# A change to a kernel

A Trainium2 kernel in Tile. Each change is traced through the code before it is run; then its result is given, and at the end why.

## The inputs

From the reference program:

~~~python
D_MODEL = 1024
BATCH = 1
SEQ = 512
DEPTH = 2
GRID_W = 64
CTX_LEN = 256
SSD_HEAD_DIM = 64
SSD_INNER = D_MODEL
SSD_HEADS = SSD_INNER // SSD_HEAD_DIM
SSD_GROUPS = 4
SSD_STATE = 128
SSD_GN = SSD_GROUPS * SSD_STATE
SSD_CONV_W = 5
SSD_CONV_DIM = SSD_INNER + 2 * SSD_GN
SSD_CHUNK = 128
NA_HEAD_DIM = 64
NA_WIDTH = D_MODEL // 2
NA_HEADS = NA_WIDTH // NA_HEAD_DIM
NA_WIN_ROWS = 8
NA_WIN_COLS = 16
DIFF_SUB_DIM = 64
DIFF_HEADS = D_MODEL // (2 * DIFF_SUB_DIM)
Q_BLOCK = 128
ROPE_BASE = 10000.0
D_FF = ((8 * D_MODEL // 3 + 255) // 256) * 256
FFN_CONV_W = 3
ALPHA = (2.0 * DEPTH) ** 0.25
BETA = (8.0 * DEPTH) ** -0.25
LN_EPS = 1e-5
RMS_EPS = 1e-5
N_EVEN = (DEPTH + 1) // 2
N_ODD = DEPTH // 2
HYB_SPLITS = [SSD_INNER, SSD_INNER + SSD_CONV_DIM, SSD_INNER + SSD_CONV_DIM + 2 * SSD_HEADS, SSD_INNER + SSD_CONV_DIM + 2 * SSD_HEADS + NA_WIDTH, SSD_INNER + SSD_CONV_DIM + 2 * SSD_HEADS + 2 * NA_WIDTH]
HYB_OUT = SSD_INNER + NA_WIDTH
~~~

The reference program's inputs, by name, type and shape:

~~~text
x: float32 [1, 512, 1024]
c: float32 [1, 1024]
ctx: float32 [1, 256, 1024]
c_ctx: float32 [1024]
ada_w: float32 [2, 1024, 6144]
ada_b: float32 [2, 6144]
ln1_g: float32 [2, 1024]
ln1_b: float32 [2, 1024]
ln2_g: float32 [2, 1024]
ln2_b: float32 [2, 1024]
ffn_w_up: float32 [2, 1024, 5632]
ffn_conv_w: float32 [2, 3, 5632]
ffn_conv_b: float32 [2, 5632]
ffn_w_down: float32 [2, 2816, 1024]
hyb_w_in: float32 [1, 1024, 4640]
ssd_conv_w: float32 [1, 5, 2048]
ssd_conv_b: float32 [1, 2048]
ssd_a_log: float32 [1, 2, 16]
ssd_dt_bias: float32 [1, 2, 16]
ssd_d: float32 [1, 2, 16]
ssd_norm_w: float32 [1, 1024]
na_rpb: float32 [1, 8, 15, 31]
hyb_w_out: float32 [1, 1536, 1024]
diff_w_in: float32 [1, 1024, 3072]
diff_lambda: float32 [1, 4, 64]
diff_subln_w: float32 [1, 128]
diff_w_out: float32 [1, 1024, 1024]
~~~

## The kernel

This version passes the check below. Parts that the changes do not touch are left out, as marked.

~~~python
# ... lines 1 to 5 stand in the diff
from concourse import mybir
F32 = mybir.dt.float32
F32R = mybir.dt.float32r
I32 = mybir.dt.int32
AF = mybir.ActivationFunctionType
OP = mybir.AluOpType
AX = mybir.AxisListType.X
PSUM = bass.MemoryType.PSUM
DRAM = bass.MemoryType.DRAM
RIGHT = "right"
D = 1024
NX = 512
NCX = 256
NT = NX + NCX
KC = 8
GW = 64
D_FF = 2816
NF = D_FF // 128
H = 16
NEG = -1.0e30
ALPHA = (2.0 * 2) ** 0.25
LN_EPS = 1e-5
RMS_EPS = 1e-5
# ... lines 29 to 34 stand in the diff
    enter = st.enter_context
    dbg = dbg or {}
    def bcast(name, off, n, parts=128):
        t = T[name]
        return bass.AP(tensor=t.tensor, offset=t.offset + off, ap=[[0, parts], [1, n]])
    def dump(name, src):
        if name in dbg:
            nc.sync.dma_start(dbg[name], src)
    cst = enter(tc.tile_pool(name="cst", bufs=1))
    blk = enter(tc.tile_pool(name="blk", bufs=18))
    rawp = enter(tc.tile_pool(name="rawp", bufs=2))
    arp = enter(tc.tile_pool(name="arp", bufs=2))
    wf = enter(tc.tile_pool(name="wf", bufs=8))
    drp = enter(tc.tile_pool(name="drp", bufs=1, space=DRAM))
    pmm = enter(tc.tile_pool(name="pmm", bufs=3, space=PSUM))
    def load_c(name, shape, eng=None):
        t = cst.tile(shape, F32, name="c_" + name)
        (eng or nc.gpsimd).dma_start(t, T[name])
        return t
    cond0 = load_c("cond", [128, KC, 2], nc.sync)
    cond = cst.tile([128, KC, 32], F32, name="condp")
# ... lines 56 to 58 left out
    adab = load_c("ada_b", [128, 2, 6, KC], nc.scalar)
# ... lines 60 to 65 left out
    ident, trif, trib, ones = (cons[:, i] for i in range(4))
    modT, biased = {}, set()
    scrM = drp.tile([2, 6, 2, 4, 2, 128], F32, name="scrM")
    W = (wf, "w")
    wring = [W]
    wcount = [0]
    def wchunk(src, shape, gate=None):
        n = int(np.prod(shape))
        wp, tag = wring[wcount[0] % len(wring)]
        wcount[0] += 1
        hi = wp.tile([128, 1024], F32R, name="whi", tag=tag)
        lo = wp.tile([128, 1024], F32R, name="wlo", tag=tag)
        raw = rawp.tile([128, 1024], F32, name="raw", tag="raw")
        nc.sync.dma_start(raw[:, :n], src)
        if gate is not None:
            nc.gpsimd.tensor_tensor(raw, raw, gate, op=OP.mult)
        nc.scalar.activation(hi[:, :n], raw[:, :n], AF.Copy)
        nc.vector.tensor_tensor(lo[:, :n], raw[:, :n], hi[:, :n].bitcast(F32), op=OP.subtract)
        return [t[:, :n].rearrange("p (a b) -> p a b", a=shape[0]) for t in (hi, lo)]
# ... lines 85 to 95 stand in the diff
                    nc.tensor.matmul(ps[32 * j:32 * j + 32, 0:128], cond[:, k2 + i, :], raw[:, i, 128 * j:128 * j + 128],
                                     start=(k2 + i == 0), stop=(k2 + i == KC - 1))
            if k2 < KC - 2:
                yield
        AB = raw[:, 0, 0:128]
        nc.scalar.copy(AB, ps[:, 0:128])
# ... lines 102 to 119 stand in the diff
            biased.add((l, w))
            nc.vector.tensor_tensor(t, t, adab[:, l, w].unsqueeze(1).to_broadcast([128, 2, KC]), op=OP.add)
        return t
    def mod_params(l, which):
        sh, sc = modv(l, 3 * which), modv(l, 3 * which + 1)
        nc.vector.tensor_scalar(sc, sc, 1.0, None, op0=OP.add)
        return sc, sh
    def fold_ln(l, which, sc, sh):
        g, b = lnp[:, l, which, 0, :], lnp[:, l, which, 1, :]
        for s in range(2):
            t = cst.tile([128, KC], F32, name=f"fl{l}{which}{s}")
# ... lines 131 to 133 left out
    def gate_rows(l, which, s, psp, pool, name, tag):
        m = modv(l, 3 * which + 2)
        G = pool.tile([128, D], F32, name=name, tag=name)
        for hf in range(2):
            ps = psp.tile([128, 512], F32, name="gps", tag=tag)
            for q in range(4):
                dg = pool.tile([128, 128], F32, name="gdg", tag="dsq", bufs=2)
# ... lines 141 to 149 left out
    def alloc_u():
        ux = [blk.tile([128, 2, 512], F32R, name="ux", tag="b") for _ in range(KC)]
        uc = [blk.tile([128, 2, 2, 256], F32R, name="uc", tag="b") for _ in range(KC // 2)]
        return ux, uc
# ... lines 154 to 157 left out
    def u_x(u, kc, hl):
        return u[0][kc][:, hl, :]
    def u_c(u, kc, hl):
        return u[1][kc // 2][:, kc % 2, hl, :]
    PASS = ((0, 0), (0, 1), (1, 0))
# ... lines 163 to 165 left out
        for kc in range(KC):
# ... lines 167 to 169 left out
    def ct_x(ps, w, u, parts=1):
# ... lines 171 to 175 left out
    def tc_mm(ps, w, u, tt):
        n = len(PASS) * KC
        i = 0
        for kc in range(KC):
            for wi, ui in PASS:
                nc.tensor.matmul(ps, u_dst(u, kc, ui, tt), w[kc // 4][wi][:, kc % 4], start=(i == 0), stop=(i == n - 1))
                i += 1
    def evac(y, ps, G, hf, tmp, bs, eng):
        t = tmp.tile([128, 512], F32, name="ev", bufs=2)
        nc.vector.tensor_tensor(t, ps, G[:, 512 * hf:512 * hf + 512], op=OP.mult)
        yh = y[:, 512 * hf:512 * hf + 512]
        eng.tensor_tensor(yh, yh, t, op=OP.add)
        if bs is not None:
            nc.vector.bn_stats(bs[:, hf], yh)
    def add_ps(y, ps, hf, bs):
        yh = y[:, 512 * hf:512 * hf + 512]
        nc.vector.tensor_tensor(yh, yh, ps, op=OP.add)
        if bs is not None:
            nc.vector.bn_stats(bs[:, hf], yh)
    def new_stats(tmp):
        return tmp.tile([128, 2, 6], F32, name="bs", bufs=4)
# ... lines 197 to 202 left out
    def ln_to_u(y, bs, tt, u, sc, sh, tmp, psp, tag, utag="uf", ubufs=2):
        mu, rs = mu_rs(bs, tmp)
        nb = tmp.tile([128, 1], F32, name="nb", bufs=4)
        nc.vector.scalar_tensor_tensor(nb, mu, -1.0, rs, op0=OP.mult, op1=OP.mult)
        s = 0 if tt < 4 else 1
        for kg in range(2):
            ys = y[:, 512 * kg:512 * kg + 512]
            nc.vector.tensor_scalar(ys, ys, mu, rs, op0=OP.subtract, op1=OP.mult)
            tp = psp.tile([128, 4, 128], F32, name="lntp", tag=tag)
            for q in range(4):
                kc = 4 * kg + q
                nc.tensor.transpose(tp[:, q], y[:, 128 * kc:128 * kc + 128], ident)
            uf = tmp.tile([128, 4, 128], F32, name="uf", tag=utag, bufs=ubufs)
            for q in range(4):
                kc = 4 * kg + q
                scq, shq = sc[:, s, kc:kc + 1], sh[:, s, kc:kc + 1]
                nc.scalar.activation(u_dst(u, kc, 0, tt), tp[:, q], AF.Identity, bias=shq, scale=scq)
                if q % 2 == 0:
                    nc.scalar.activation(uf[:, q], tp[:, q], AF.Identity, bias=shq, scale=scq)
                else:
                    nc.vector.tensor_scalar(uf[:, q], tp[:, q], scq, shq, op0=OP.mult, op1=OP.add)
                eng = nc.gpsimd if q % 2 == 0 else nc.vector
                eng.tensor_tensor(u_dst(u, kc, 1, tt), uf[:, q], u_dst(u, kc, 0, tt).bitcast(F32), op=OP.subtract)
    def affine(y, gb):
        for c in range(0, D, 256):
            for t, op in zip(gb, (OP.mult, OP.add)):
                nc.gpsimd.tensor_tensor(y[:, c:c + 256], y[:, c:c + 256], t[:, c:c + 256], op=op)
    def gb_rows(l, which, pool, tag=None, bufs=None):
        out = []
        for i, nm in enumerate(("ln_g", "ln_b")):
            t = pool.tile([128, D], F32, name=f"gb{i}", tag=tag or f"gb{i}", bufs=bufs)
            nc.gpsimd.dma_start(t, bcast(nm, (l * 2 + which) * D, D))
            out.append(t)
        return out
    hyb = ExitStack()
    pss = hyb.enter_context(tc.tile_pool(name="pss", bufs=3, space=PSUM))
    pna = hyb.enter_context(tc.tile_pool(name="pna", bufs=2, space=PSUM))
    rr = cst.tile([128, 6], F32, name="rr")
    u = alloc_u()
    sc0 = cst.tile([128, 2, KC], F32, name="sc00")
    sh0 = cst.tile([128, 2, KC], F32, name="sh00")
# ... lines 244 to 278 stand in the diff
    sp = s1.enter_context(tc.tile_pool(name="sp", bufs=1))
    s2 = ExitStack()
    np_ = s2.enter_context(tc.tile_pool(name="np", bufs=1, side=RIGHT))
    sh6 = [128, 6, 32]
    dsum = sp.tile([128, 16], F32, name="dsum")
    dt = sp.tile(sh6, F32, name="dt")
    a = sp.tile(sh6, F32, name="a")
    acs = sp.tile(sh6, F32, name="acs")
    sd = sp.tile(sh6, F32, name="sd")
    cd = sp.tile(sh6, F32, name="cd")
    wst = sp.tile(sh6, F32, name="wst")
# ... lines 290 to 299 left out
    def dt_dense():
# ... lines 301 to 304 left out
        dtc.append(blk.tile([32, NT], F32, name="dtc", tag="b"))
        nc.scalar.copy(dtc[0][:, 0:512], dps[0:32])
        nc.scalar.copy(dtc[0][:, 512:768], dpc[0:32, 0:256])
    def time_steps():
        tp = pss.tile([128, 6, 32], F32, name="dtp", tag="ax")
        for tt in range(6):
# ... lines 311 to 313 left out
        nc.vector.tensor_tensor(v, tp, dtb.unsqueeze(1).to_broadcast(sh6), op=OP.add)
        nc.vector.scalar_tensor_tensor(e, v, -1.0, v, op0=OP.mult, op1=OP.max)
        nc.scalar.activation(e, e, AF.Exp, scale=-1.0)
# ... lines 317 to 356 left out
        nc.vector.tensor_scalar(acs, acs, -1.0, None, op0=OP.mult)
        nc.vector.tensor_tensor(dsum, dsk[:, 0], dsk[:, 1], op=OP.add)
    def conv5(ci, src, n, dst):
        nc.scalar.activation(dst, src, AF.Identity, bias=scw[:, ci, 5:6], scale=scw[:, ci, 2:3])
        for tap in (0, 1, 3, 4):
            d = tap - 2
# ... lines 363 to 387 stand in the diff
            for i in range(2):
                for j in range(2):
                    tt = 2 * t2 + i
                    nc.tensor.transpose(p[:, i, 128 * j:128 * j + 128], X[j][:, 128 * tt:128 * tt + 128], ident)
# ... lines 392 to 408 stand in the diff
        hs = slice(4 * g, 4 * g + 4)
        Bt = sp.tile([128, 6, 128], F32, name="Bt", bufs=1)
        for c0, cn in ((0, 4), (4, 2)):
            p = pss.tile([128, 4, 128], F32, name="btp", tag="ax")
            for c in range(cn):
                nc.tensor.transpose(p[:, c], Bc[:, 128 * (c0 + c):128 * (c0 + c) + 128], ident)
            nc.scalar.copy(Bt[:, c0:c0 + cn], p[:, 0:cn])
# ... lines 416 to 422 stand in the diff
        def scaled(c, w, name, eng):
            xd = sp.tile([128, 2, 4, 64], F32, name=name, tag="f2", bufs=4)
            eng.tensor_tensor(xd, xs[c].rearrange("p (h q) -> p h q", q=64).unsqueeze(1).to_broadcast(b4),
                              w[:, c, :, hs].unsqueeze(3).to_broadcast(b4), op=OP.mult)
            return xd
        xw = {}
        for k in range(5):
            for c in (FO[k], BO[k]):
                if c not in xw:
                    xw[c] = scaled(c, wsg, "xw", nc.gpsimd)
            p = pss.tile([128, 2, 256], F32, name="Sps", tag="ax")
# ... lines 434 to 438 left out
            else:
                nc.gpsimd.tensor_tensor(PV[k], PV[k - 1], cdk[:, k, :, hs].unsqueeze(3).to_broadcast(b4), op=OP.mult)
                nc.vector.tensor_tensor(pv, pv, p, op=OP.add)
            yield
        for c in (4, 5, 0, 1, 2, 3):
            E = blk.tile([128, 2, 4, 128], F32, name="E", tag="b")
            base = scr[g, c].rearrange("d h l -> (d h l)")
            nc.gpsimd.dma_start(E.rearrange("p d h l -> p (d h l)"), base.unsqueeze(0).to_broadcast([128, 1024]))
            nc.gpsimd.affine_select(out=E[:, 0], in_=E[:, 0], pattern=[[0, 4], [1, 128]], compare_op=OP.is_ge,
                                    fill=NEG, base=0, channel_multiplier=-1)
            nc.gpsimd.affine_select(out=E[:, 1], in_=E[:, 1], pattern=[[0, 4], [-1, 128]], compare_op=OP.is_ge,
                                    fill=NEG, base=0, channel_multiplier=1)
            for d in range(2):
# ... lines 452 to 461 stand in the diff
            ds_ = [d for d, k in ((0, kf), (1, kb)) if k > 0]
            for d in ds_:
                k = (kf, kb)[d]
                nc.tensor.matmul(op_[:, d], Cc[:, 128 * c:128 * c + 128], PV[k - 1][:, d].rearrange("p h q -> p (h q)"), start=True, stop=True)
            d0, d1 = ds_[0], ds_[-1] + 1
            nc.vector.tensor_tensor(t1[:, d0:d1], op_[:, d0:d1].rearrange("p d (h q) -> p d h q", q=64),
                                    sdg[:, c, d0:d1, hs].unsqueeze(3).to_broadcast([128, d1 - d0, 4, 64]), op=OP.mult)
            xD = sp.tile([128, 4, 64], F32, name="xD", tag="xD", bufs=2)
            nc.gpsimd.tensor_tensor(xD, xs[c].rearrange("p (h q) -> p h q", q=64),
# ... lines 471 to 481 stand in the diff
            nc.gpsimd.dma_start(scrY[c, :, 256 * g:256 * g + 256], yf)
            nc.scalar.activation(t1[:, 0].rearrange("p h q -> p (h q)"), yf, AF.Square, accum_out=ssq[:, c, g:g + 1])
            yield
    def cbm(t, o=0):
        return t[:, o:o + 512].rearrange("p (cb r c) -> p r cb c", cb=8, r=8)
    def nat(t):
        return t.rearrange("p (r cb c) -> p r cb c", cb=8, r=8)
    def dense_na(p):
        q = np_.tile([128, NT], F32, name="q", bufs=2)
        k = np_.tile([128, NT], F32, name="k", bufs=2)
        v = np_.tile([128, NT], F32, name="v")
        for i, (dst, sc_) in enumerate(((q, 0.125), (k, 1.0), (v, 1.0))):
            w = wchunk(T["w_qkv"][p, i], (KC, 128))
            px = pmm.tile([128, 512], F32, name="px", tag="mm")
            ct_x(px, w, u)
            pc = pmm.tile([128, 512], F32, name="pc", tag="mm")
            ct_c(pc[:, 0:256], w, u)
# ... lines 499 to 506 stand in the diff
        Ss = []
        for e in range(2):
            hp = slice(64 * e, 64 * e + 64)
            S = pool[0].tile([128, 512], F32, name="S", tag=pool[1])
            o = 0
            for k0, m in segs:
                nc.tensor.matmul(S[:, o:o + m], q[hp, qo:qo + 128], k[hp, k0:k0 + m], start=True, stop=True)
                o += m
            if bias is not None:
                m = segs[0][1]
                nc.vector.tensor_tensor(S[:, 0:m], S[:, 0:m], bias[:, e, 256 - m:256], op=OP.add)
            P = np_.tile([128, 512], F32, name="P", bufs=2)
            nm = np_.tile([128, 2], F32, name="nm", bufs=4)
            nc.vector.tensor_reduce(nm[:, 0:1], S[:, 0:n], axis=AX, op=OP.max, negate=True)
            nc.scalar.activation(P[:, 0:n], S[:, 0:n], AF.Exp, bias=nm[:, 0:1], accum_out=nm[:, 1:2])
            nc.vector.reciprocal(nm[:, 1:2], nm[:, 1:2])
            nc.vector.tensor_scalar(P[:, 0:n], P[:, 0:n], nm[:, 1:2], None, op0=OP.mult)
            PT = S.rearrange("p (c q) -> p c q", q=128)
            o = 0
            for i, c in enumerate(chunks):
                m = toks[c][1]
                nc.tensor.transpose(PT[0:m, i], P[:, o:o + m], ident)
                o += m
            Pt = np_.tile([128, 4, 128], F32, name="Pt", bufs=2)
            i = 0
            while i < len(chunks):
                m = toks[chunks[i]][1]
                j = i
                while j < len(chunks) and toks[chunks[j]][1] == m:
                    j += 1
                nc.any.tensor_copy(Pt[0:m, i:j], PT[0:m, i:j])
                i = j
            Ss.append((S, Pt))
        av = Ss[0][0][:, 0:128]
        for e in range(2):
            hp = slice(64 * e, 64 * e + 64)
            for i, c in enumerate(chunks):
                m = toks[c][1]
                nc.tensor.matmul(av[hp], V[0:m, c, hp], Ss[e][1][0:m, i], start=(i == 0), stop=(i == len(chunks) - 1))
        out(av)
    def na_pair(p, q, k, v, pools):
        V = np_.tile([128, 7, 128], F32, name="V")
        for grp in ((1, 2, 3, 5), (6, 0, 4)):
            tp = pna.tile([128, 4, 128], F32, name="vtp", tag="na")
            for i, c in enumerate(grp):
                o, n = toks[c]
                nc.tensor.transpose(tp[0:n, i], v[:, o:o + n], ident)
            for i, c in enumerate(grp):
                n = toks[c][1]
                nc.scalar.copy(V[0:n, c], tp[0:n, i])
        yield
        att = np_.tile([128, NT], F32, name="att")
        anat = att[:, 0:512].rearrange("p (r cb c) -> p cb r c", cb=8, r=8)
        for b in range(4):
            chunks, k0, nl = NA_BLOCKS[b]
            bt = np_.tile([128, 2, 256], F32, name="bt", bufs=1)
            nc.sync.dma_start(bt, T["na_bias"][p, b])
            na_unit(q, k, V, 128 * b, [(k0, nl), (512, 256)], chunks + (5, 6), bt,
                    lambda av: nc.scalar.copy(anat[:, 2 * b:2 * b + 2], av.rearrange("p (cb r c) -> p cb r c", cb=2, r=8)),
                    pools[b % len(pools)])
            yield
        for t in range(2):
            na_unit(q, k, V, 512 + 128 * t, [(512, 256)], (5, 6), None,
                    lambda av: nc.scalar.copy(att[:, 512 + 128 * t:640 + 128 * t], av), pools[t % len(pools)])
# ... lines 571 to 598 stand in the diff
    nc.vector.tensor_reduce(ssr, ssq, axis=AX, op=OP.add)
    nc.vector.tensor_scalar(ssr, ssr, 1.0 / D, RMS_EPS, op0=OP.mult, op1=OP.add)
    nc.vector.tensor_copy(rr, rsqrt_(ssr, sp))
# ... lines 602 to 622 stand in the diff
                nc.tensor.transpose(tp[:, q], yr[:, 512 * kg + 128 * q:512 * kg + 128 * q + 128], ident)
# ... lines 624 to 677 stand in the diff
        n = NT if with_ctx else NX
        sR = ExitStack()
        fR = sR.enter_context(tc.tile_pool(name=f"fR{l}", bufs=1, side=RIGHT))
        acts = {}
        def conv3(ci, src, m, dst):
            f = fcw[:, l, ci]
            nc.scalar.activation(dst, src, AF.Identity, bias=f[:, 3:4], scale=f[:, 1:2])
            for tap in (0, 2):
                d = tap - 1
                lo, hi_ = max(0, -d), m - max(0, d)
                nc.vector.scalar_tensor_tensor(dst[:, lo:hi_], src[:, lo + d:hi_ + d], f[:, tap:tap + 1], dst[:, lo:hi_],
                                               op0=OP.mult, op1=OP.add)
        def up(j, parts):
            hv = []
            if with_ctx:
                pc = pmm.tile([128, 2, 256], F32, name="fpc", tag="mm")
            for i in range(2):
                w = wchunk(T["w_up"][l, j, i], (KC, 128))
                px = pmm.tile([128, 512], F32, name="fpx", tag="mm")
# ... lines 697 to 706 left out
            if not with_ctx or j % 6 < 4:
                at_ = fR.tile([128, 2, n], F32R, name="fact", bufs=4 if with_ctx else 6)
            else:
                at_ = six.tile([128, 2, n], F32R, name="fact", tag="six")
# ... lines 711 to 713 left out
        def down(gs):
# ... lines 715 to 718 left out
            for tt in range(n // 128):
                bs = new_stats(fL) if tail else None
                for hf in range(2):
                    ps = pd.tile([128, 512], F32, name="pdn", tag="ax")
# ... lines 723 to 752 left out
        fL = sL.enter_context(tc.tile_pool(name=f"fL{l}", bufs=1))
        pd = sL.enter_context(tc.tile_pool(name=f"pd{l}", bufs=3, space=PSUM))
        pt = sL.enter_context(tc.tile_pool(name=f"pt{l}", bufs=2, space=PSUM))
        G = [gate_rows(l, 1, s, pd, fL, f"G{s}", "ax") for s in range(2 if with_ctx else 1)]
# ... lines 757 to 784 left out
    def d_v(hp):
        w = wrows(T["w_dv"][hp], 2, (4, 256))
        V = six.tile([128, 6, 256], F32, name="dV", tag="six")
        for tt in range(6):
# ... lines 789 to 793 left out
        for _ in range(n):
            v = next(gen)
        return v
    V = take(d_v(0), 6)
# ... lines 798 to 803 left out
    dp = s7.enter_context(tc.tile_pool(name="dp", bufs=1))
# ... lines 805 to 821 left out
        raw = dp.tile([128, NX], F32, name="qraw", tag="qraw", bufs=2)
        nc.scalar.activation(raw, px, AF.Copy, scale=scale)
# ... lines 824 to 837 left out
        pc = pmm.tile([128, 512], F32, name="dpc", tag="mm")
# ... lines 839 to 858 left out
        for tt in range(4):
# ... lines 860 to 904 left out
        acts = []
# ... lines 906 to 920 left out
    def d_out(hs, acts, last=False):
        ws = [wchunk(T["w_do"][h], (1, 1024), G) for h in hs]
        n = 3 * len(hs)
        for tt in range(4):
            bs = new_stats(dp) if last else None
            for hf in range(2):
                ps = pmm.tile([128, 512], F32, name="dpo", tag="mm")
# ... lines 928 to 938 left out
    G = gate_rows(1, 0, 0, pmm, dp, "G", "mm")
    obs = []
    for h in range(8):
# ... lines 942 to 949 left out
        if h % 2 == 1:
            V = Vn
# ... lines 952 to 958 left out
    gb = gb_rows(1, 0, blk, "b")
# ... lines 960 to 963 left out
    for tt in range(4):
# ... lines 965 to 995 left out
def _na_bias(rpb):
    out = np.full((8, 4, 128, 256), NEG, np.float32)
    qi = np.arange(128)
    for b in range(4):
        _, k0, nl = NA_BLOCKS[b]
        qt = 128 * b + qi
        kt = k0 + np.arange(nl)
# ... lines 1003 to 1011 left out
def prep(inp):
    f = {k: np.asarray(v) for k, v in inp.items()}
    A = {}
# ... lines 1015 to 1032 left out
    A["sublnw"] = f["diff_subln_w"][0].reshape(128, 1)
    A["a_log"] = f["ssd_a_log"][0]
    A["dt_bias"] = f["ssd_dt_bias"][0]
    A["ssd_d"] = f["ssd_d"][0]
    A["lam"] = f["diff_lambda"][0]
    A["na_bias"] = _na_bias(f["na_rpb"][0]).reshape(4, 2, 4, 128, 256).transpose(0, 2, 3, 1, 4)
    w = f["hyb_w_in"][0]
    ar = np.arange
    A["w_z"] = np.stack([_tiles(w, 256 * g + ar(256)) for g in range(4)])
    A["w_x"] = np.stack([np.stack([_tiles(w, 1024 + 256 * g + 128 * i + ar(128)) for i in range(2)]) for g in range(4)])
# ... lines 1043 to 1049 stand in the diff
    A["w_dqk"] = np.stack([np.stack([_tiles(w, 1024 * i + 128 * h + ar(128)) for i in range(2)]) for h in range(8)])
    A["w_dv"] = np.stack([_tiles(w, 2048 + 256 * p + ar(256)) for p in range(4)])
    A["w_do"] = f["diff_w_out"][0].reshape(8, 128, 1024)
    FLAT = {"w_z": 1, "w_x": 2, "w_bc": 2, "w_qkv": 2, "w_out": 2, "w_up": 3, "w_dqk": 2, "w_dv": 1}
    for k, n in FLAT.items():
        a = np.ascontiguousarray(A[k])
        A[k] = a.reshape(a.shape[:n + 1] + (-1,))
    return {k: np.ascontiguousarray(v) for k, v in A.items()}
def kernel(**inputs):
    import concourse.bacc as _bacc
    from concourse.bass_utils import run_bass_kernel_spmd as _run
    arrays = prep(inputs)
    nc = _bacc.Bacc("TRN2", target_bir_lowering=False, num_devices=1)
    T = {}
# ... lines 1064 to 1070 stand in the diff
~~~

## The check

Each version is built for the chip and then run in the instruction-level simulator with its race detector on. The run must end, and the outputs must be finite and agree with the reference within bounds. A version can fail by a data race, a semaphore race, a deadlock, NaN or inf, wrong values, a read of memory that it has not written, or a refusal by the build. The simulator fills memory that was never written with NaN and refuses most reads of bytes that still belong to an earlier tile. Tile gives a tile its slot at its first write; tiles of one tag take their slots in the order in which the code first writes them, while other ready work may be reordered; a deadlock over slots is found when the kernel is built.

## Change 1, to the kernel above

~~~diff
--- before.py
+++ after.py
@@ -1,5 +1,6 @@
 import math
 from contextlib import ExitStack
+from itertools import chain
 import numpy as np
 import concourse.bass as bass
 import concourse.tile as tile
@@ -29,6 +30,8 @@
 LAM_INIT = 0.8 - 0.6 * math.exp(-0.3 * 1)
 CB_CHUNKS = [(0, 64), (64, 128), (192, 128), (320, 128), (448, 64)]
 NA_BLOCKS = [((0, 1), 0, 192), ((1, 2), 64, 256), ((2, 3), 192, 256), ((3, 4), 320, 192)]
+LOWER = 0
+FEV = 2
 def emit(tc, T, dbg=None):
     nc = tc.nc
     st = ExitStack()
@@ -85,11 +88,11 @@
     def wrows(src, n, shape):
         m = shape[0] * shape[1]
         return [wchunk(src[:, m * i:m * i + m], shape) for i in range(n)]
-    def ada_steps(l, w, h, pool, tag, rp=None, rtag=None):
+    def ada_steps(l, w, h, pool, tag):
         ps = pool.tile([128, 512], F32, name="adaps", tag=tag)
         src = T["ada_w"][l].rearrange("(k p) c -> p k c", p=128)
         for k2 in range(0, KC, 2):
-            raw = (rp or arp).tile([128, 2, 512], F32, name="araw", tag=rtag or "ar")
+            raw = arp.tile([128, 2, 512], F32, name="araw", tag="ar")
             nc.sync.dma_start(raw, src[:, k2:k2 + 2, 1024 * w + 512 * h:1024 * w + 512 * h + 512])
             for i in range(2):
                 for j in range(4):
@@ -102,18 +105,32 @@
         if (l, w) not in modT:
             modT[l, w] = cst.tile([128, 2, KC], F32, name=f"mod{l}{w}")
         m = modT[l, w][:, :, 4 * h:4 * h + 4]
-        if rp is not None:
-            nc.tensor.transpose(ps[:, 128:256], AB, ident)
-            nc.vector.tensor_copy(m, ps[:, 128:256].rearrange("p (j x) -> p x j", j=4)[:, 0:2])
-        else:
-            for j in range(4):
-                nc.sync.dma_start(scrM[l, w, h, j], AB[32 * j:32 * j + 2])
-            for s in range(2):
-                nc.sync.dma_start(m[:, s], scrM[l, w, h, :, s].rearrange("j p -> p j"))
+        for j in range(4):
+            nc.sync.dma_start(scrM[l, w, h, j], AB[32 * j:32 * j + 2])
+        for s in range(2):
+            nc.sync.dma_start(m[:, s], scrM[l, w, h, :, s].rearrange("j p -> p j"))
         yield
-    def ada(l, w, h, rp=None, rtag=None):
-        for _ in ada_steps(l, w, h, pmm, "mm", rp, rtag):
+    def ada(l, w, h):
+        for _ in ada_steps(l, w, h, pmm, "mm"):
             pass
+    def ada_first(w, q, pool):
+        ps = pna.tile([128, 512], F32, name="adaps", tag="na")
+        src = T["ada_w"][0].rearrange("(k p) c -> p k c", p=128)
+        for k4 in range(0, KC, 4):
+            raw = pool.tile([128, 4, 256], F32, name="araw", tag="st")
+            nc.sync.dma_start(raw, src[:, k4:k4 + 4, 1024 * w + 256 * q:1024 * w + 256 * q + 256])
+            for i in range(4):
+                for j in range(4):
+                    nc.tensor.matmul(ps[32 * j:32 * j + 32, 0:64], cond[:, k4 + i, :], raw[:, i, 64 * j:64 * j + 64],
+                                     start=(k4 + i == 0), stop=(k4 + i == KC - 1))
+        AB = raw[:, 0, 0:64]
+        nc.scalar.copy(AB, ps[:, 0:64])
+        if (0, w) not in modT:
+            modT[0, w] = cst.tile([128, 2, KC], F32, name=f"mod0{w}")
+        m = modT[0, w][:, :, 2 * q:2 * q + 2]
+        nc.tensor.transpose(ps[0:64, 128:256], AB, ident)
+        for r in range(2):
+            nc.vector.tensor_copy(m[64 * r:64 * r + 64], ps[0:64, 128 + 32 * r:256].rearrange("p (j x) -> p x j", x=32)[:, 0:2, 0::2])
     def modv(l, w):
         t = modT[l, w]
         if (l, w) not in biased:
@@ -244,35 +261,37 @@
     s0 = ExitStack()
     stp = s0.enter_context(tc.tile_pool(name="stp", bufs=20, side=RIGHT))
     def load_u(h):
-        ada(0, 1, h, stp, "st")
-        ada(0, 0, h, stp, "st")
-        ks = slice(4 * h, 4 * h + 4)
-        b4 = [128, 2, 4]
-        nc.vector.scalar_tensor_tensor(sc0[:, :, ks], modT[0, 1][:, :, ks], 1.0, adab[:, 0, 1, ks].unsqueeze(1).to_broadcast(b4),
+        ada_first(1, h, stp)
+        ada_first(0, h, stp)
+        ks = slice(2 * h, 2 * h + 2)
+        b2 = [128, 2, 2]
+        nc.vector.scalar_tensor_tensor(sc0[:, :, ks], modT[0, 1][:, :, ks], 1.0, adab[:, 0, 1, ks].unsqueeze(1).to_broadcast(b2),
                                        op0=OP.add, op1=OP.add)
-        nc.vector.tensor_tensor(sh0[:, :, ks], modT[0, 0][:, :, ks], adab[:, 0, 0, ks].unsqueeze(1).to_broadcast(b4), op=OP.add)
+        nc.vector.tensor_tensor(sh0[:, :, ks], modT[0, 0][:, :, ks], adab[:, 0, 0, ks].unsqueeze(1).to_broadcast(b2), op=OP.add)
         for part, n, s in (("xT", 512, 0), ("cT", 256, 1)):
-            per = 1024 // n
-            for k0 in range(4 * h, 4 * h + 4, per):
-                raw = stp.tile([128, per, n], F32, name="xraw", tag="st")
-                nc.sync.dma_start(raw, T[part][:, k0:k0 + per, :])
-                for i in range(per):
-                    kc = k0 + i
-                    scq, shq = sc0[:, s, kc:kc + 1], sh0[:, s, kc:kc + 1]
-                    hi, lo = (u_x if s == 0 else u_c)(u, kc, 0), (u_x if s == 0 else u_c)(u, kc, 1)
-                    nc.scalar.activation(hi, raw[:, i], AF.Identity, bias=shq, scale=scq)
-                    eng = nc.gpsimd if s == 1 else nc.vector
-                    eng.tensor_scalar(raw[:, i], raw[:, i], scq, shq, op0=OP.mult, op1=OP.add)
-                    eng.tensor_tensor(lo, raw[:, i], hi.bitcast(F32), op=OP.subtract)
+            raw = stp.tile([128, 2, n], F32, name="xraw", tag="st")
+            nc.sync.dma_start(raw, T[part][:, ks, :])
+            for i in range(2):
+                kc = 2 * h + i
+                scq, shq = sc0[:, s, kc:kc + 1], sh0[:, s, kc:kc + 1]
+                hi, lo = (u_x if s == 0 else u_c)(u, kc, 0), (u_x if s == 0 else u_c)(u, kc, 1)
+                nc.scalar.activation(hi, raw[:, i], AF.Identity, bias=shq, scale=scq)
+                eng = nc.gpsimd if s == 1 else nc.vector
+                eng.tensor_scalar(raw[:, i], raw[:, i], scq, shq, op0=OP.mult, op1=OP.add)
+                eng.tensor_tensor(lo, raw[:, i], hi.bitcast(F32), op=OP.subtract)
     load_u(0)
     dtw = wchunk(T["w_dt"].rearrange("p k n -> p (k n)"), (KC, 32))
-    wbc0 = wchunk(T["w_bc"][0, 0], (KC, 128))
+    wbc = [wchunk(T["w_bc"][0, 0], (KC, 128))]
     load_u(1)
+    wbc.append(wchunk(T["w_bc"][0, 1], (KC, 128)))
+    load_u(2)
+    load_u(3)
+    wpre = {(8, 0): wbc[0], (8, 1): wbc[1], (0, 0): wchunk(T["w_x"][0, 0], (KC, 128))}
     s0.close()
-    scw = load_c("scw", [128, 16, 6])
-    lnp = load_c("lnp", [128, 2, 2, 2, KC])
-    fcw = load_c("fcw", [128, 2, 2 * NF, 4])
-    sublnw = load_c("sublnw", [128, 1])
+    scw = load_c("scw", [128, 16, 6], nc.sync)
+    lnp = load_c("lnp", [128, 2, 2, 2, KC], nc.sync)
+    fcw = load_c("fcw", [128, 2, 2 * NF, 4], nc.sync)
+    sublnw = load_c("sublnw", [128, 1], nc.sync)
     scrY = drp.tile([6, 128, D], F32, name="scrY")
     scrA = drp.tile([4, 128, NT], F32, name="scrA")
     s1 = ExitStack()
@@ -363,25 +382,39 @@
             lo, hi_ = max(0, -d), n - max(0, d)
             nc.vector.scalar_tensor_tensor(dst[:, lo:hi_], src[:, lo + d:hi_ + d], scw[:, ci, tap:tap + 1], dst[:, lo:hi_],
                                            op0=OP.mult, op1=OP.add)
-    def xbc_slab(src, cis, tmp):
-        outs = []
-        pc = pmm.tile([128, 2, 256], F32, name="pc", tag="mm")
+    def xbc_slab(src, cis, tmp, outs):
+        pl, tg = (pss, "ax") if cis[0] == 0 else (pmm, "mm")
+        pc = pl.tile([128, 2, 256], F32, name="pc", tag=tg)
         for i, ci in enumerate(cis):
-            px = pmm.tile([128, 512], F32, name="px", tag="mm")
-            w = wbc0 if cis == (8, 12) and i == 0 else wchunk(src[i], (KC, 128))
+            px = pl.tile([128, 512], F32, name="px", tag=tg)
+            w = wpre.pop((cis[0], i), None) or wchunk(src[i], (KC, 128))
             ct_x(px, w, u)
             ct_c(pc[:, i], w, u)
             o = blk.tile([128, NT], F32, name="xt", tag="b") if tmp else sp.tile([128, NT], F32, name="xc", tag="xc", bufs=4)
-            if i == 1:
+            if i == 1 and cis != (8, 12):
                 fill()
             conv5(ci, px, 512, o[:, 0:512])
             conv5(ci, pc[:, i], 256, o[:, 512:768])
             nc.scalar.activation(o, o, AF.Silu)
             outs.append(o)
-        return outs
+            yield
     def dense_ssd(g):
-        BC = xbc_slab(T["w_bc"][g], (8 + g, 12 + g), False)
-        X = xbc_slab(T["w_x"][g], (2 * g, 2 * g + 1), True)
+        BC, X, zs = [], [], []
+        yield from xbc_slab(T["w_bc"][g], (8 + g, 12 + g), False, BC)
+        yield from xbc_slab(T["w_x"][g], (2 * g, 2 * g + 1), True, X)
+        if g == 0:
+            time_steps()
+        w = wrows(T["w_z"][g], 2, (4, 256))
+        for t2 in range(3):
+            pz = pmm.tile([128, 2, 256], F32, name="pz", tag="mm")
+            zt = sp.tile([128, 2, 256], F32, name="zs", tag="zs", bufs=3)
+            for i in range(2):
+                tc_mm(pz[:, i], w, u, 2 * t2 + i)
+            nc.scalar.activation(zt, pz, AF.Silu)
+            zs += [zt[:, 0], zt[:, 1]]
+        dense[g] = BC, X, zs
+        yield
+    def x_rows(BC, X, zs):
         xs = []
         for t2 in range(3):
             p = pmm.tile([128, 2, 256], F32, name="xtp", tag="mm")
@@ -392,17 +425,6 @@
             xt = sp.tile([128, 2, 256], F32, name="xs", tag="xs", bufs=6)
             nc.scalar.copy(xt, p)
             xs += [xt[:, 0], xt[:, 1]]
-        if g == 0:
-            time_steps()
-        w = wrows(T["w_z"][g], 2, (4, 256))
-        zs = []
-        for t2 in range(3):
-            pz = pmm.tile([128, 2, 256], F32, name="pz", tag="mm")
-            zt = sp.tile([128, 2, 256], F32, name="zs", tag="zs", bufs=3)
-            for i in range(2):
-                tc_mm(pz[:, i], w, u, 2 * t2 + i)
-            nc.scalar.activation(zt, pz, AF.Silu)
-            zs += [zt[:, 0], zt[:, 1]]
         return BC, xs, zs
     def ssd_group(g, BC, xs, zs):
         Bc, Cc = BC
@@ -416,7 +438,6 @@
         yield
         PVb = [blk.tile([128, 2, 2, 4, 64], F32, name="PV", tag="b") for _ in range(3)]
         PV = [PVb[k // 2][:, k % 2] for k in range(5)]
-        dtg = dt.rearrange("p c (d h) -> p c d h", d=2)
         wsg = wst.rearrange("p c (d h) -> p c d h", d=2)
         sdg = sd.rearrange("p c (d h) -> p c d h", d=2)
         b4 = [128, 2, 4, 64]
@@ -452,10 +473,13 @@
                 for h in range(4):
                     i = 16 * d + 4 * g + h
                     nc.scalar.activation(E[:, d, h], E[:, d, h], AF.Exp, bias=acs[:, c, i:i + 1])
+            M = E[:, 0]
+            for h in range(4):
+                nc.vector.tensor_scalar(E[:, 1, h], E[:, 1, h], dt[:, c, 16 + 4 * g + h:17 + 4 * g + h], None, op0=OP.mult)
+                nc.vector.scalar_tensor_tensor(M[:, h], M[:, h], dt[:, c, 4 * g + h:4 * g + h + 1], E[:, 1, h], op0=OP.mult, op1=OP.add)
             gp = pss.tile([128, 512], F32, name="gp", tag="ax")
             nc.tensor.matmul(gp[:, 0:128], Bc[:, 128 * c:128 * c + 128], Cc[:, 128 * c:128 * c + 128], start=True, stop=True)
-            for d in range(2):
-                nc.vector.tensor_tensor(E[:, d], E[:, d], gp[:, 0:128].unsqueeze(1).to_broadcast([128, 4, 128]), op=OP.mult)
+            nc.vector.tensor_tensor(M, M, gp[:, 0:128].unsqueeze(1).to_broadcast([128, 4, 128]), op=OP.mult)
             kf, kb = FO.index(c), BO.index(c)
             op_ = pss.tile([128, 2, 256], F32, name="op", tag="ax")
             t1 = sp.tile([128, 2, 4, 64], F32, name="t1", tag="f2", bufs=4)
@@ -471,11 +495,9 @@
                                     dsum[:, hs].unsqueeze(2).to_broadcast([128, 4, 64]), op=OP.mult)
             for d in ds_:
                 nc.gpsimd.tensor_tensor(xD, xD, t1[:, d], op=OP.add)
-            xd = scaled(c, dtg, "xd", nc.vector)
             dg = gp[:, 128:384].rearrange("p (h q) -> p h q", q=64)
             for h in range(4):
-                for d in range(2):
-                    nc.tensor.matmul(dg[:, h], E[:, d, h], xd[:, d, h], start=(d == 0), stop=(d == 1))
+                nc.tensor.matmul(dg[:, h], M[:, h], xs[c][:, 64 * h:64 * h + 64], start=True, stop=True)
             nc.vector.tensor_tensor(xD, xD, dg, op=OP.add)
             yf = xD.rearrange("p h q -> p (h q)")
             nc.vector.tensor_tensor(yf, yf, zs[c], op=OP.mult)
@@ -499,8 +521,10 @@
             for r in range(0, 8, 4):
                 nc.scalar.activation(cbm(dst)[:, r:r + 4], nat(px)[:, r:r + 4], AF.Copy, scale=sc_)
             nc.scalar.activation(dst[:, 512:768], pc[:, 0:256], AF.Copy, scale=sc_)
+            yield
         fill()
-        return q, k, v
+        densen[p] = q, k, v
+        yield
     toks = CB_CHUNKS + [(512, 128), (640, 128)]
     def na_unit(q, k, V, qo, segs, chunks, bias, out, pool):
         n = sum(m for _, m in segs)
@@ -571,28 +595,39 @@
             yield
         nc.sync.dma_start(scrA[p], att)
         dump(f"att{p}", att)
-    def run(*gens):
+    def run(gens, filler=()):
+        filler = iter(filler)
         gens = list(gens)
+        i = 0
         while gens:
             for g in list(gens):
                 if next(g, g) is g:
                     gens.remove(g)
+            i += 1
+            p = tc.cur_priority
+            tc.cur_priority = p + LOWER
+            if i % FEV == 0:
+                next(filler, None)
+            tc.cur_priority = p
+        for _ in filler:
+            pass
     dt_dense()
     PNA = (pna, "na")
-    dn = dense_na
+    dense, densen = {}, {}
     bg[:] = [(0, w, h) for w in (2, 4, 3, 5) for h in range(2)]
-    S = dense_ssd(0)
-    run(ssd_group(0, *S))
-    S = dense_ssd(1)
-    N = dn(0)
-    run(ssd_group(1, *S), na_pair(0, *N, [PNA]))
-    S = dense_ssd(2)
-    N = dn(1)
-    run(ssd_group(2, *S), na_pair(1, *N, [PNA]))
-    S = dense_ssd(3)
-    N = dn(2)
-    run(ssd_group(3, *S), na_pair(2, *N, [PNA]))
-    N = dn(3)
+    for _ in dense_ssd(0):
+        pass
+    S = x_rows(*dense[0])
+    for g in range(4):
+        gens = [ssd_group(g, *S)]
+        if g > 1:
+            gens.append(na_pair(g - 2, *densen[g - 2], [PNA]))
+        fil = [dense_ssd(g + 1)] if g < 3 else [dense_na(2), dense_na(3)]
+        if 0 < g < 3:
+            fil.append(dense_na(g - 1))
+        run(gens, chain(*fil))
+        if g < 3:
+            S = x_rows(*dense[g + 1])
     while bg:
         fill()
     ssr = sp.tile([128, 6], F32, name="ssr")
@@ -602,21 +637,17 @@
     s1.close()
     s4 = ExitStack()
     op4 = s4.enter_context(tc.tile_pool(name="op4", bufs=1))
-    swx = ExitStack()
-    wx2 = swx.enter_context(tc.tile_pool(name="wx2", bufs=4))
-    wring[:] = [W, W, (wx2, "w")]
     nw = op4.tile([128, D], F32, name="nw")
     nc.gpsimd.dma_start(nw, bcast("normw", 0, D))
-    gb = gb_rows(0, 0, op4)
     sc1, sh1 = mod_params(0, 1)
     fold_ln(0, 0, sc1, sh1)
     G = [gate_rows(0, 0, s, pss, op4, f"G{s}", "ax") for s in range(2)]
     acts, atts, Yt = {}, {}, {}
-    def prep_y(tt, get):
+    def prep_y(tt):
         yr = arp.tile([128, D], F32, name="yr", tag="ar")
         nc.sync.dma_start(yr, scrY[tt])
         nc.vector.scalar_tensor_tensor(yr, yr, rr[:, tt:tt + 1], nw, op0=OP.mult, op1=OP.mult)
-        acts[tt] = get()
+        acts[tt] = [blk.tile([128, KC, 128], F32R, name=f"act{i}", tag="b") for i in range(2)]
         for kg in range(2):
             tp = pss.tile([128, 4, 128], F32, name="ytp", tag="ax")
             for q in range(4):
@@ -624,54 +655,60 @@
             ks = slice(4 * kg, 4 * kg + 4)
             nc.scalar.copy(acts[tt][0][:, ks], tp)
             nc.vector.tensor_tensor(acts[tt][1][:, ks], tp, acts[tt][0][:, ks].bitcast(F32), op=OP.subtract)
-    def prep_att(p, o, n, at_):
-        ar_ = op5.tile([128, 512], F32, name="ar", bufs=2)
-        nc.sync.dma_start(ar_[:, 0:n], scrA[p, :, o:o + n])
-        nc.scalar.copy(at_[:, 0], ar_[:, 0:n])
-        nc.vector.tensor_tensor(at_[:, 1], ar_[:, 0:n], at_[:, 0].bitcast(F32), op=OP.subtract)
-        atts[p, o] = at_
+    def prep_att(p):
+        ar_ = op5.tile([128, NT], F32, name="ar", bufs=2)
+        nc.sync.dma_start(ar_, scrA[p])
+        atts[p] = [op5.tile([128, NT], F32R, name=f"att{p}{i}") for i in range(2)]
+        nc.scalar.copy(atts[p][0], ar_)
+        nc.vector.tensor_tensor(atts[p][1], ar_, atts[p][0].bitcast(F32), op=OP.subtract)
     def load_res(tt):
         Yt[tt] = blk.tile([128, D], F32, name="y", tag="b")
         nc.sync.dma_start(Yt[tt], T["x_tc"][128 * tt:128 * tt + 128])
-    for tt in range(4):
-        prep_y(tt, lambda: [blk.tile([128, KC, 128], F32R, name=f"act{i}", tag="b") for i in range(2)])
-    run(na_pair(3, *N, [PNA, (pss, "ax")]))
+    def out_y():
+        for hf in range(2):
+            w = [wchunk(T["w_out"][hf, s], (2, 512)) for s in range(3)]
+            for tt in range(6):
+                ps = pmm.tile([128, 512], F32, name="po", tag="mm")
+                m = 0
+                for kt in range(6):
+                    for wi, ui in PASS:
+                        nc.tensor.matmul(ps, acts[tt][ui][:, kt], w[kt // 2][wi][:, kt % 2], start=(m == 0), stop=(m == 17))
+                        m += 1
+                evac(Yt[tt], ps, G[0 if tt < 4 else 1], hf, op4, None, nc.gpsimd)
+                yield
+    def out_att():
+        wring[:] = [W, W, (wx2, "w")]
+        w = [[wchunk(T["w_out"][hf, 3 + s], (2, 512)) for s in range(3)] for hf in range(2)]
+        wring[:] = [W]
+        for tt in range(6):
+            bs = new_stats(op4)
+            for hf in range(2):
+                ps = pmm.tile([128, 512], F32, name="po", tag="mm")
+                m = 0
+                for kt in range(6):
+                    for wi, ui in PASS:
+                        lhs = acts[tt][ui][:, 6 + kt] if kt < 2 else atts[kt - 2][ui][:, 128 * tt:128 * tt + 128]
+                        nc.tensor.matmul(ps, lhs, w[hf][kt // 2][wi][:, kt % 2], start=(m == 0), stop=(m == 17))
+                        m += 1
+                evac(Yt[tt], ps, G[0 if tt < 4 else 1], hf, op4, bs, nc.gpsimd if hf == 0 else nc.vector)
+            ln_to_u(Yt[tt], bs, tt, u2, sc1, sh1, op4, pss, "ax")
+    for tt in range(6):
+        prep_y(tt)
+    for tt in range(6):
+        load_res(tt)
+    run([na_pair(2, *densen[2], [PNA]), na_pair(3, *densen[3], [(pss, "ax")])], out_y())
     s2.close()
     s2 = ExitStack()
     op5 = s2.enter_context(tc.tile_pool(name="op5", bufs=1, side=RIGHT))
+    wx2 = s2.enter_context(tc.tile_pool(name="wx2", bufs=4, side=RIGHT))
+    gb = gb_rows(0, 0, op5)
     for p in range(4):
-        prep_att(p, 0, 512, blk.tile([128, 2, 512], F32R, name="att2", tag="b"))
+        prep_att(p)
+    u2 = alloc_u()
+    out_att()
     for tt in range(6):
-        load_res(tt)
-    u2 = alloc_u()
-    def out_proj(tts, o):
-        for hf in range(2):
-            w = [c for s in range(3) for c in wrows(T["w_out"][hf, s], 2, (2, 512))]
-            for i, tt in enumerate(tts):
-                ps = pmm.tile([128, 512], F32, name="po", tag="mm")
-                m = 0
-                for kt in range(12):
-                    for wi, ui in PASS:
-                        lhs = acts[tt][ui][:, kt] if kt < 8 else atts[kt - 8, o][:, ui, 128 * i:128 * i + 128]
-                        nc.tensor.matmul(ps, lhs, w[kt // 2][wi][:, kt % 2], start=(m == 0), stop=(m == 35))
-                        m += 1
-                if hf == 0:
-                    stats[tt] = new_stats(op4)
-                evac(Yt[tt], ps, G[0 if tt < 4 else 1], hf, op4, stats[tt], nc.gpsimd if hf == 0 else nc.vector)
-                if hf == 1:
-                    ln_to_u(Yt[tt], stats[tt], tt, u2, sc1, sh1, op4, pss, "ax")
-        for tt in tts:
-            affine(Yt[tt], gb)
-            dump(f"h1_{tt}", Yt[tt])
-    stats = {}
-    for tt in (4, 5):
-        prep_y(tt, lambda: [op5.tile([128, KC, 128], F32R, name=f"actc{tt}{i}") for i in range(2)])
-    for p in range(4):
-        prep_att(p, 512, 256, op5.tile([128, 2, 256], F32R, name=f"attc{p}"))
-    out_proj(range(4), 0)
-    out_proj(range(4, 6), 512)
-    swx.close()
-    wring[:] = [W]
+        affine(Yt[tt], gb)
+        dump(f"h1_{tt}", Yt[tt])
     s2.close()
     six = enter(tc.tile_pool(name="six", bufs=2, side=RIGHT))
     def ffn(l, u, Y, with_ctx, u_next, last, close, pieces=()):
@@ -1043,7 +1080,7 @@
     A["w_bc"] = np.stack([np.stack([_tiles(w, 2048 + 512 * i + 128 * g + ar(128)) for i in range(2)]) for g in range(4)])
     A["w_dt"] = _tiles(w, 3072 + ar(32))
     A["w_qkv"] = np.stack([np.stack([_tiles(w, 3104 + 512 * i + 128 * p + ar(128)) for i in range(3)]) for p in range(4)])
-    A["w_out"] = f["hyb_w_out"][0].reshape(3, 4, 128, 2, 512).transpose(3, 0, 2, 1, 4)
+    A["w_out"] = f["hyb_w_out"][0].reshape(6, 2, 128, 2, 512).transpose(3, 0, 2, 1, 4)
     A["w_up"] = f["ffn_w_up"].reshape(2, KC, 128, 2, NF, 128).transpose(0, 4, 3, 2, 1, 5)
     A["w_down"] = f["ffn_w_down"].reshape(2, NF, 128, 1024)
     w = f["diff_w_in"][0]
@@ -1064,7 +1101,7 @@
     for k, a in arrays.items():
         T[k] = nc.dram_tensor("in_" + k, a.shape, mybir.dt.from_np(a.dtype), kind="ExternalInput").ap()
     T["out"] = nc.dram_tensor("out_0", (NX, D), F32, kind="ExternalOutput").ap()
-    with tile.TileContext(nc) as tc:
+    with tile.TileContext(nc, schedule_with_timeline_sim=True) as tc:
         emit(tc, T)
     r = _run(nc, [{"in_" + k: a for k, a in arrays.items()}], core_ids=[0])
     return r.results[0]["out_0"].reshape(1, NX, D)
~~~

### Trace

**Step 1. The diff, hunk by hunk.**
- Imports and constants: `chain`, `LOWER = 0`, `FEV = 2`.
- `ada_steps`/`ada` lose `rp`/`rtag`. They keep tag "ar" and the DRAM scratch `scrM`.
- New `ada_first(w, q, pool)`: PSUM `pna` "na", SBUF `stp` "st", writes `modT[0, w]`.
- `load_u` goes by quarters. Four weight chunks are preloaded into "w". The constants move to `nc.sync`.
- `xbc_slab` and `dense_ssd` become generators. X of g=0 uses `pss` "ax". `x_rows` is split out.
- `ssd_group`: `dt` moves from `xd` into `M`, with one matmul per head.
- `dense_na` yields and stores into `densen`.
- `run` gains a filler, and the schedule is rebuilt. The last run holds `na_pair(2)` and `na_pair(3)` together.
- Output projection: `out_y`, then `out_att`; 12 act tiles and 6 y tiles in `blk` "b"; `op5` and `wx2` on the right side.
- `w_out` reshape `(6, 2, 128, 2, 512)`; `schedule_with_timeline_sim=True`.

**Step 2. Does `ada_first` put each channel in its place?**
- Quarter q, block j, column c is channel 256q+64j+c, so kc = 2q + j//2 and p = 64(j%2)+c.
- The transpose puts it at `ps[c, 128+32j+x]`.
- r=0 views 128 columns as j=0..3, and `0::2` takes 0 and 2. r=1 views columns 160:256 as j=1..3 and takes 1 and 3. Both give [64, 2, 2], the shape of `m[64r:64r+64]`.
- The four accumulation groups sit in different quadrants. The Trainium skill's PSUM page makes `first_mm` clear bank × written quadrants only, so they do not disturb one another. The transpose comes after the copy of `ps`. The indices agree.

**Step 3. Is every preloaded weight the right one, and do eight "w" slots suffice?**
- `dtw`, `wbc[0]`, `wbc[1]` and the `w_x[0,0]` chunk take 2 slots each, 8 in all.
- The next chunk is `w_x[0,1]`. It needs `dtw` freed, and `dt_dense()` reads that earlier.
- Keys (8,0), (8,1), (0,0) match `cis` (8,12) and (0,1). For g=1 the keys start at 9 and 2, so `pop` returns None. Nothing is misread.

**Step 4. The PSUM tags in dense work.**
- X of g=0 takes px, pc, px: three "ax" slots. `time_steps` follows after the conv5 reads.
- In `pmm`, px0 is free after its conv5 before `fill()` asks for a fourth. This holds.

**Step 5. Does the merged `M` compute the same sum?**
- Formerly Σ_d E_d·gp times (xs·dt_d). Now M = E0·dt_f + (E1·dt_b), then times gp.
- `dt` is indexed by source partition and column 4g+h or 16+4g+h, the same partition as `xs[c]`'s contraction rows.
- Each output is one matmul with start and stop, in disjoint columns of the gp bank. The result agrees mathematically.

**Step 6. Filler against `ssd_group`.**
- "b": u takes 12, PV 3, next xt 2, leaving 1 for E. Every E is freed within its own chunk iteration.
- "zs" has 3 slots. The first zs of g+1 waits for chunks 4 and 5 of group g. Up to three `pz` then hold `pmm`, but `ssd_group` uses only `pss`, so the old group continues.
- "xc": 4 slots for 2+2 tiles. Tight, but it moves.

**Step 7. `dense_na(3)` before `na_pair(2)`.**
- Pool `np_` has `bufs=1`, and `v` names no other count. v(3) waits for v(2), which is read by pair 2's V transposes, later in the code.
- Do those transposes need v(3)? They need v(2), a "na" bank and V(1)'s slot, and pair 1 ends in run g=3. So they can go first and free v(2).
- q and k have two slots: q(3) and k(3) wait on pair 1, which finishes. This wait resolves.

**Step 8. Two `na_pair` generators together.** The call is `run([na_pair(2, ..., [PNA]), na_pair(3, ..., [(pss, "ax")])], out_y())`. Separate PSUM tags are given, but the SBUF tiles come from the same `np_`: V one slot, att one, bt one, P two, Pt two, nm four. By hand:
- Trip 1, pair 2: writes V(2), yields. Pair 3: V(3) is next of tag "V", and must wait for V(2)'s last reader.
- Trip 2, pair 2 block 0: Pt(2,0,e0) and Pt(2,0,e1) are written, read by the `av` matmuls with V(2), and released.
- Trip 2, pair 3 block 0: bt, S, P and PT need no V. Pt(3,0,e0) and Pt(3,0,e1) take both Pt slots. Their only readers are `nc.tensor.matmul(av[hp], V[0:m, c, hp], Ss[e][1][0:m, i], ...)`, with V = V(3).
- Trip 3, pair 2 block 1: Pt(2,1,e0) is the next first write of "Pt". It needs a slot from Pt(3,0,·).

Can any order avoid it? Pt(2,1) waits for Pt(3,0), which waits for the av matmul on V(3). V(3) waits for V(2)'s release, and V(2) is still read by pair 2's blocks 1, 2, 3 and its two context units, all of which need Pt(2,1) or later. Tag order forbids Pt(2,1) going ahead of Pt(3,0), so the cycle is closed.

**Step 9. Is the cycle broken by something else printed?**
- `V = np_.tile([128, 7, 128], F32, name="V")` gives neither tag nor bufs. Both calls run the same line, so they share one tag with the pool's `bufs=1`.
- att adds a second wait of the same kind: att(3)'s first copy needs att(2) released by `nc.sync.dma_start(scrA[p], att)` at pair 2's end.
- Earlier runs hold at most one `na_pair` each, so only the last run meets this.
- Filler `out_y` touches no `np_` tile, and `LOWER = 0` leaves priorities as they are. The cycle stands.

**Step 10. The remaining places.**
- "b" in the out phase: 12 acts + 6 y = 18 slots. u's last reads are `dense_na(3)`'s matmuls, which precede. `u2` needs 12 slots while y holds 6 and the acts hold 12, and `ln_to_u` writes u2 inside `out_att`. For tt=0, hi and lo writes reach all 8 ux tiles, yet only acts[0]'s two slots are free and acts[1] awaits its own matmuls. Those do not depend on u2, but they need `pmm` slots freed by `evac`, which also runs without u2. Stats have 4 buffers and `mu_rs` can read them, so later rows appear able to proceed. Part of that chain is left out. No finding is taken here.
- `w_out`: [hf, 6, 128, 2, 512] matches `wchunk(..., (2, 512))`, with s = kt//2 and 3+s for the second half. Rows are right.
- `op5` plus `wx2`: ar 6 KiB, att 24, wx2 16, gb 8, in all 54. Formerly the matching parts came to 52. Growth is small and the total cannot be formed.

**Step 11. Weighing.** The values in the new modulation, the merged M and the reordered `w_out` check out. The fault met first is the slot cycle V(3) / Pt(3,0) / Pt(2,1) in the last run. It holds on every schedule, since tag order is fixed, and it is found while the kernel is built. A space refusal is possible but unsupported. The forecast is a deadlock over slots.

Verdict before the run: it deadlocks (chance of passing: 4 in 100).

### Result

The version deadlocked.

~~~text
DeadlockException: Deadlock detected!
Tile bt_5654 (needed by I-5655, InstDMACopy from kernel.py::587) is waiting for a slot of tag 'bt' (without tag= or offset=, a tile's tag is its name) of pool 'np' (bufs=1); all of that tag's slots are held by bt_5608.
Tile S_5610 (needed by I-5611, InstMatmult from kernel.py::537) is waiting for a slot of tag 'na' of pool 'pna' (bufs=2); all of that tag's slots are held by vtp_5591, vtp_5600.
Tile V_5590 (needed by I-5596, InstTensorCopy from kernel.py::580) is waiting for a slot of tag 'V' (without tag= or offset=, a tile's tag is its name) of pool 'np' (bufs=1); all of that tag's slots are held by V_5573.
Tile S_5800 (needed by I-5801, InstMatmult from kernel.py::537) is waiting for a slot of tag 'ax' of pool 'pss' (bufs=3); all of that tag's slots are held by S_5656, S_5673, S_5784.
Tile araw_7902 (needed by I-7903, InstDMACopy from kernel.py::96) is waiting for a slot of tag 'ar' of pool 'arp' (bufs=2); all of that tag's slots are held by araw_7704, araw_7714.
Tile po_6584 (needed by I-6585, InstMatmult from kernel.py::691) is waiting for a slot of tag 'mm' of pool 'pmm' (bufs=3); all of that tag's slots are held by po_6467, po_6490, po_6561.
Tile raw_7279 (needed by I-7280, InstDMACopy from kernel.py::82) is waiting for a slot of tag 'raw' (without tag= or offset=, a tile's tag is its name) of pool 'rawp' (bufs=2); all of that tag's slots are held by raw_7101, raw_7187.
Tile whi_7099 (needed by I-7103, InstActivation from kernel.py::85) is waiting for a slot of tag 'w' of pool 'wf' (bufs=8); all of that tag's slots are held by whi_6430, whi_6442, whi_6448, whi_6460, wlo_6431, wlo_6443, wlo_6449, wlo_6461.
If the tiles on a line above must be live at the same time, raise bufs= for their tag or give some of them another tag.
  line 1104, in kernel: with tile.TileContext(nc, schedule_with_timeline_sim=True) as tc:
~~~

## Trying a fix

Step 8 found the overlap of pairs 2 and 3. The message closes its cycle sooner: S_5610 of pair 2 waits for 'na', held by pair 3's vtp_5591 and vtp_5600; V_5590 must receive them but waits for V_5573, which pair 2 still reads. Chaining the pairs removes the overlap without space.

~~~diff
--- before.py
+++ after.py
@@ -697,5 +697,5 @@
     for tt in range(6):
         load_res(tt)
-    run([na_pair(2, *densen[2], [PNA]), na_pair(3, *densen[3], [(pss, "ax")])], out_y())
+    run([chain(na_pair(2, *densen[2], [PNA]), na_pair(3, *densen[3], [(pss, "ax")]))], out_y())
     s2.close()
     s2 = ExitStack()
~~~

Pair 3's first writes now follow all of pair 2's code, so V, att, bt and both PSUM tags pass from finished users, while out_y still fills between units. No space is added. The open risk is out_att: u2's first 8 tiles need acts 0 to 3 freed, and their matmuls and evac do not need u2; acts 4 and 5 supply the last 4. Values of the new parts are still unrun. A pass is likely. Chance of passing: 85 in 100.

The patched version passed the check.

The pass confirms that the slot cycle goes once the pairs follow one another, and that nothing hidden behind it fails this check; the patched version was not run on a chip. It also bears out the forecast for u2's slots. The patch cures the fault and gives up the alternation of pairs 2 and 3, while `out_y` still fills between units. Splitting vtp, V and att instead was not tried, so neither its slots nor its space is shown.

## Why change 1 failed

The deciding rule is the stated behaviour of Tile: a slot is given at the first write, in code order within a tag. The `pools` argument of `na_pair` places only the S tiles. Both pairs take their `vtp` from `pna.tile(..., tag="na")` and V from `np_`, so the order in which the generators advance decides who holds them. Before the change each `run` held at most one pair, and that kept those two tags free of the overlap.

On a chip. The build stops while the instructions are being ordered, so no program exists and nothing reaches a chip.

The trace in hindsight. Step 8 decided it: two pairs share a one-slot V, and that edge is real. The rest of its chain is not what the message reports.
- Step 8, "Separate PSUM tags are given": S alone is separated; vtp of both pairs stays on "na", and the step left out pair 3's.
- Step 8, "Pt(2,0,e0) and Pt(2,0,e1) are written, read by the `av` matmuls": pair 2's first S never gets a slot, so neither Pt is written.
- Step 8, "Pt(3,0,e0) and Pt(3,0,e1) take both Pt slots": pair 3's bt_5654 waits for bt_5608, which pair 2 holds, so block 0 of pair 3 stops at its bias and writes no Pt.
- Step 11, "The fault met first is the slot cycle V(3) / Pt(3,0) / Pt(2,1)": the build stops before any Pt of pair 2 is written.

The Pt cycle would likely close once vtp were separate; that was not run. The patched version has neither it nor the att wait of step 9 against a pair still in progress. Its tile counts in the out phase are unchanged, so its pass settles step 10's doubts about u2 slots and about space.

To carry over. When two generators that used to run one after the other are interleaved, list each tag's first writes in the new order, including staging tiles whose pool is fixed and not passed in. Check whether one generator's staging tiles can hold every slot while waiting for a tile that the other still holds, and whether the other needs one of those slots before it can release that tile.
